# A change to a kernel

A Trainium2 kernel in raw Bass. Each change is traced through the code before it is run; then its result is given, and at the end why.

## The inputs

From the reference program:

~~~python
D_MODEL = 1024
BATCH = 1
SEQ = 256
DEPTH = 2
DEC_BATCH = 8
DEC_SEQ = 8
PAST_LEN = 2048
PAGE_SIZE = 128
BRANCH_WIDTH = D_MODEL // 2
N_BRANCH = 3
LRU_WIDTH = BRANCH_WIDTH
LRU_BLOCKS = 8
LRU_BLOCK = LRU_WIDTH // LRU_BLOCKS
CONV_WIDTH = 4
LRU_C = 8.0
MLA_HEADS = 8
QK_NOPE = 64
QK_ROPE = 32
QK_HEAD = QK_NOPE + QK_ROPE
V_HEAD = BRANCH_WIDTH // MLA_HEADS
Q_LORA = D_MODEL // 4
KV_LORA = D_MODEL // 4
ROPE_THETA = 10000.0
Q_BLOCK = 128
ATTN_SCALE = QK_HEAD ** -0.5
CHUNK = 128
SGU_WIDTH = BRANCH_WIDTH
SGU_GROUPS = 4
SGU_GROUP_DIM = SGU_WIDTH // SGU_GROUPS
D_FF = ((8 * D_MODEL + 3 * 256 - 1) // (3 * 256)) * 256
EPS = 1e-6
NEG_INF = -1e30
OFF_CQ = LRU_WIDTH
OFF_CKV = OFF_CQ + Q_LORA
OFF_KPE = OFF_CKV + KV_LORA
OFF_U = OFF_KPE + QK_ROPE
OFF_V = OFF_U + SGU_WIDTH
OFF_G = OFF_V + SGU_WIDTH
IN_WIDTH = OFF_G + N_BRANCH * D_MODEL
kernel_name = 'hybrid_rglru_mla_chunkmlp_decode_step'
~~~

The reference program's inputs, by name, type and shape:

~~~text
x_prompt: float32 [1, 256, 1024]
x_sample: float32 [8, 8, 1024]
cache_kv_latent: float32 [2, 160, 128, 256]
cache_k_rope: float32 [2, 160, 128, 32]
page_table: int32 [8, 16]
state_rglru_h: float32 [2, 8, 512]
state_rglru_conv: float32 [2, 8, 3, 512]
attn_norm: float32 [2, 1024]
w_in: float32 [2, 1024, 5152]
conv_w: float32 [2, 4, 512]
conv_b: float32 [2, 512]
lru_gate_a_w: float32 [2, 8, 64, 64]
lru_gate_a_b: float32 [2, 8, 64]
lru_gate_x_w: float32 [2, 8, 64, 64]
lru_gate_x_b: float32 [2, 8, 64]
lru_lambda: float32 [2, 512]
q_a_norm: float32 [2, 256]
w_uq: float32 [2, 256, 768]
kv_a_norm: float32 [2, 256]
w_ukv: float32 [2, 256, 1024]
q_nope_norm: float32 [2, 64]
q_rope_norm: float32 [2, 32]
k_nope_norm: float32 [2, 64]
k_rope_norm: float32 [2, 32]
sgu_ln_g: float32 [2, 512]
sgu_ln_b: float32 [2, 512]
sgu_w: float32 [2, 4, 128, 128]
sgu_b: float32 [2, 4, 128]
w_branch: float32 [2, 3, 512, 1024]
w_out: float32 [2, 1024, 1024]
ffn_norm: float32 [2, 1024]
w_gate: float32 [2, 1024, 2816]
w_up: float32 [2, 1024, 2816]
w_down: float32 [2, 2816, 1024]
~~~

## The kernel

This version passes the check below. Parts that the changes do not touch are left out, as marked.

~~~python
from contextlib import ExitStack
import numpy as np
import concourse.bass as bass
from concourse import mybir
DEPTH, D, SEQ, NB, NT = 2, 1024, 256, 8, 8
TS = NB * NT
T = SEQ + TS
KT = D // 128
H, DN, DR, DV = 8, 64, 32, 64
HT = H * NT
KVL = 256
PAGE, NPG, PAST, NPHYS = 128, 16, 2048, 160
NF = 2816 // 128
UNIT = 1024
SLOTS = 3
N_A, N_D, N_E, N_F, N_G = 19, 36, 8, 2 * NF, NF
UNITS = N_A + N_D + N_E + N_F + N_G
U_D, U_E, U_F, U_G = N_A, N_A + N_D, N_A + N_D + N_E, N_A + N_D + N_E + N_F
assert UNITS % SLOTS == 0
EPS = 1e-6
SCALE = float((DN + DR) ** -0.5)
# ... lines 22 to 27 stand in the diff
        at[name] = (n, n + width)
        n += width
    return at, n
VEC, NVEC = _columns((("attn_g", 8), ("ffn_g", 8), ("conv_w", 16), ("conv_b", 4), ("ba", 4), ("bx", 4),
                      ("lam", 4), ("qa_g", 2), ("kva_g", 2), ("qn_g", 1), ("kn_g", 1), ("qr_g", 1),
                      ("kr_g", 1), ("ln_g", 4), ("ln_b", 4), ("h0", 4 * NB), ("conv0", 4 * NB * 3)))
CONST, NCONST = _columns((("ident", 128), ("blk64", 128), ("blk32", 128), ("rot", 128), ("sel", 512),
                          ("cos", T), ("sin", T), ("mask", 384)))
BANK_USES = [36, 36, 36, 35, 14, 18, 15, 7]
def build_program(nc, ins, outs):
# ... lines 38 to 40 left out
    def sb(name, shape, dt=f32, on=None):
        return (on or ctx).enter_context(nc.sbuf_tensor(name, shape, dt))
    x = sb("x", [128, KT, T])
    h_hi, h_lo = sb("h_hi", [128, KT, T], f32r), sb("h_lo", [128, KT, T], f32r)
    raw = sb("raw", [128, SLOTS, UNIT])
# ... lines 46 to 53 left out
    table = sb("table", [1, NB * NPG], i32)
# ... lines 55 to 65 left out
    st1.close()
    y1_hi, y1_lo = sb("y1_hi", [128, 4, T], f32r), sb("y1_lo", [128, 4, T], f32r)
    st = ExitStack()
    comb_hi = sb("comb_hi", [128, 2, 2, 320], f32r, on=st)
    comb_lo = sb("comb_lo", [128, 2, 2, 320], f32r, on=st)
    qabs = sb("qabs", [128, 2, NB, HT], on=st)
# ... lines 72 to 81 stand in the diff
    qn = sb("qn", [128, 4, T], on=st2)
    qpe = sb("qpe", [128, 2, T], on=st2)
    st3 = ExitStack()
    tmp8 = sb("tmp8", [128, KT, T], on=st3)
    cq = sb("cq", [128, 2, T], on=st3)
    cq_hi, cq_lo = sb("cq_hi", [128, 2, T], f32r, on=st3), sb("cq_lo", [128, 2, T], f32r, on=st3)
    ge = sb("ge", [128, 4, T], on=st3)
    wgate = sb("wgate", [128, 2, 4, 128], on=st3)
    wsp = sb("wsp", [128, 4, 128], on=st3)
    wss = sb("wss", [TS, 4, TS], on=st3)
    sbias = sb("sbias", [128, 4, T], on=st3)
# ... lines 93 to 111 stand in the diff
    sraw = sb("sraw", [128, 2, NPG, 128], on=st4)
    prob = sb("prob", [128, NPG, HT], on=st4)
    kss = sb("kss", [128, 2, NPG, H], on=st4)
    m1 = sb("m1", [128, HT], on=st4)
    snp = sb("snp", [TS, HT], on=st4)
    mx = sb("mx", [HT, 1 + HT + 2], on=st4)
    page = [sb(f"page{i}", [128, NPG, PGW], on=st4) for i in (1, 0)][::-1]
    st4.close()
    st.close()
    st5 = ExitStack()
# ... lines 122 to 131 left out
    PS = ctx.enter_context(nc.psum_tensor("PS", [128, 8, 512], f32))
    eps_t = small[:, 47:48]
    def cst(name):
        return const[:, CONST[name][0]:CONST[name][1]]
    def v(name, i=0, n=1):
        return vec[:, VEC[name][0] + i:VEC[name][0] + i + n]
    def f(t):
        return t.bitcast(f32)
# ... lines 140 to 142 left out
    waits_passed = ctx.enter_context(nc.semaphore("waits_passed"))
    class Signal:
        def __init__(self, name, per_layer, credit=0):
            self.sem = ctx.enter_context(nc.semaphore(name))
            self.per_layer, self.credit = per_layer, credit
        def at(self, l, n):
            return l * self.per_layer + (n + self.credit)
    loaded = Signal("inputs_loaded", 0)
# ... lines 151 to 154 left out
    raw_in = [Signal(f"weights_loaded{s}", 16 * UNITS // SLOTS) for s in range(SLOTS)]
    hi_done = Signal("weights_hi", UNITS)
    lo_done = Signal("weights_lo", UNITS)
    unit_done = Signal("unit_done", UNITS, credit=SLOTS)
# ... lines 159 to 233 left out
    ps_mm = Signal("prompt_scores", H)
    ps_max = Signal("prompt_max", H)
    ps_exp = Signal("prompt_exp", H)
    ps_prob = Signal("prompt_prob", H)
    ps_tr = Signal("prompt_prob_transposed", H)
    ps_pT = Signal("prompt_probT", H)
# ... lines 240 to 246 stand in the diff
    pt_mm = Signal("page_transposed", NPG * NB)
# ... lines 248 to 253 stand in the diff
    pk_ss = Signal("page_norms", NPG * NB)
    s_rs = Signal("seq_rs", NB)
    s_used = Signal("seq_scores_used", NB)
    s_m1 = Signal("seq_page_max", NB)
    s_m1T = Signal("seq_max_transposed", NB)
# ... lines 259 to 262 left out
    s_pv = Signal("seq_pv", NB)
# ... lines 264 to 279 left out
    out_sent = Signal("outputs_sent", 16 * 5)
    y_sent = Signal("y_sent", 0)
    def unit_at(c, i=0, step=0):
        return i * step + c, c % SLOTS, i * (step // SLOTS) + c // SLOTS
# ... lines 284 to 291 stand in the diff
        def last(self, l, b):
            n = self.base[b] + self.inside[b]
            return bank_free[b].at(l, n if self.i is None else self.i * self.step[b] + n)
        def take(self, l, b):
# ... lines 296 to 310 left out
    @block.sync
    def _(sp):
        sp.dma_start(x[:], ins["xT"]).then_inc(loaded.sem, 16)
        sp.dma_start(const[:], ins["consts"]).then_inc(loaded.sem, 16)
# ... lines 315 to 325 stand in the diff
        sp.wait_ge(out_sent.sem, DEPTH * out_sent.per_layer)
    @block.gpsimd
# ... lines 328 to 339 stand in the diff
            pool.dma_start(vec[:], ins["vecs"][bass.ds(l, 1)].rearrange("o p n -> p (o n)")).then_inc(vec_in.sem, 16)
            pool.wait_ge(unit_done.sem, unit_done.at(l, 0))
            pool.sem_inc(waits_passed, 1)
            for t_, n_ in ((wgate, "wgate"), (wsp, "wsp"), (wss, "wss"), (sbias, "sbias")):
                src = ins[n_][bass.ds(l, 1)]
# ... lines 345 to 348 left out
            pool.sem_inc(waits_passed, 1)
            nc.gpsimd.affine_select(out=wsp[:], in_=wsp[:], compare_op=ALU.is_ge, fill=0.0, base=0,
                                    pattern=[[0, 4], [1, 128]], channel_multiplier=-1)
            nc.gpsimd.affine_select(out=wss[:], in_=wss[:], compare_op=ALU.is_ge, fill=0.0, base=0,
                                             pattern=[[0, 4], [1, TS]], channel_multiplier=-1).then_inc(sgu_w.sem, 1)
            pool.wait_ge(kpe_ready.sem, kpe_ready.at(l, 1))
            pool.sem_inc(waits_passed, 1)
            pool.wait_ge(cscaled.sem, cscaled.at(l, 2))
            pool.sem_inc(waits_passed, 1)
            pool.dma_start(outs["lat"][bass.ds(l, 1)].rearrange("o p k t -> p (o k) t"), lat[:]).then_inc(out_sent.sem, 16)
            pool.dma_start(outs["kpe"][bass.ds(l, 1)].rearrange("o p t -> p (o t)"), kpe[0:DR, :]).then_inc(out_sent.sem, 16)
            for n, src in ((0, va), (1, ua)):
                pool.wait_ge(gsq.sem, gsq.at(l, n + 1))
                pool.sem_inc(waits_passed, 1)
# ... lines 363 to 365 left out
                if n == 0:
                    pool.wait_ge(lru_h.sem, lru_h.at(l, 1))
                    pool.sem_inc(waits_passed, 1)
                    pool.dma_start(outs["hlast"][bass.ds(l, 1)].rearrange("o p k t -> p (o k) t"), hlast[:]).then_inc(out_sent.sem, 16)
                    pool.dma_start(outs["convn"][bass.ds(l, 1)].rearrange("o p k b t -> p (o k) b t"), convn[:]).then_inc(out_sent.sem, 16)
            pool.wait_ge(vln.sem, vln.at(l, 1))
            pool.sem_inc(waits_passed, 1)
            pool.dma_start(outs["vrows"][bass.ds(l, 1)].rearrange("o p k t -> p (o k) t"), va[:, :, SEQ:T]).then_inc(out_sent.sem, 16)
            pool.wait_ge(y2_ready.sem, y2_ready.at(l, 1))
            pool.sem_inc(waits_passed, 1)
            pool.wait_ge(y0_ready.sem, y0_ready.at(l, 1))
            pool.sem_inc(waits_passed, 1)
            pool.wait_ge(qpe_ready.sem, qpe_ready.at(l, 1))
            pool.sem_inc(waits_passed, 1)
            pool.wait_ge(out_sent.sem, out_sent.at(l, 80))
            pool.sem_inc(waits_passed, 1)
# ... lines 382 to 394 left out
            pool.sem_inc(waits_passed, 1)
            pat = [[8, NB], [0, H], [1, NT]]
# ... lines 397 to 399 left out
            nc.gpsimd.affine_select(out=snew[:], in_=snew[:], compare_op=ALU.is_ge, fill=MASKED, base=0,
                                                pattern=[[-8, NB], [0, H], [0, NT]], channel_multiplier=1).then_inc(sn_ready.sem, 1)
            pool.wait_ge(abs_ready.sem, abs_ready.at(l, 1))
            pool.sem_inc(waits_passed, 1)
            pool.wait_ge(wk_ready.sem, wk_ready.at(l, 1))
            pool.sem_inc(waits_passed, 1)
            pool.wait_ge(y1p.sem, y1p.at(l, 4))
# ... lines 407 to 415 stand in the diff
                q0 = 0 if par else 288
                for k in range(2):
                    src = qabs[:, k, bass.ds(b, 1), :].rearrange("p o (g c) -> p (o g) c", g=2)
                    nc.gpsimd.tensor_copy(comb_hi[:, k, :, q0:q0 + 32], src)
                pool.drain()
                for k in range(2):
                    src = qabs[:, k, bass.ds(b, 1), :].rearrange("p o (g c) -> p (o g) c", g=2)
# ... lines 423 to 431 stand in the diff
                    s = c % 2
                    src = page[par][:, 4 * c:4 * c + 4, 0:DR].rearrange("p a (o c) -> p a o c", o=1).to_broadcast([128, 4, 2, DR])
                    dst = rope4[:, s].rearrange("p a (o c) -> p a o c", o=4)
# ... lines 435 to 451 stand in the diff
        pe.sem_inc(unit_done.sem, SLOTS)
        for b in range(8):
            pe.sem_inc(bank_free[b].sem, 1)
        pe.wait_ge(loaded.sem, 48)
        pe.wait_ge(consts_set.sem, 2)
        def tiles(out, slot, pairs, first=True, last=True):
            for n, (t, a_hi, a_lo) in enumerate(pairs):
                c = slice(128 * t, 128 * t + 128)
                for m, (w, a) in enumerate(((w_hi, a_hi), (w_hi, a_lo), (w_lo, a_hi))):
                    done = mm(out, w[:, slot, c], a, start=first and n == 0 and m == 0,
                              stop=last and n == len(pairs) - 1 and m == 2)
            return done
        def full_unit(l, u, slot, bank):
            pe.wait_ge(lo_done.sem, lo_done.at(l, u + 1))
            pe.wait_ge(bank_free[bank].sem, banks.take(l, bank))
            tiles(PS[:, bank, 0:T], slot, [(k, h_hi[:, k, :], h_lo[:, k, :]) for k in range(KT)]).then_inc(unit_done.sem, 1)
# ... lines 468 to 477 left out
        def project(l):
# ... lines 479 to 491 left out
            mm(PS[:, 7, 0:T], cst("blk32"), tmp8[:, 4, :], start=True, stop=True).then_inc(cstat.sem, 1)
# ... lines 493 to 496 left out
            mm(PS[:, 4, 0:T], cst("rot"), kpe[:], start=True, stop=True).then_inc(krot_mm.sem, 1)
# ... lines 498 to 500 left out
            for j in range(4):
                pe.wait_ge(conv_done.sem, conv_done.at(l, j + 1))
                for g in range(2):
                    b = 4 + (2 * j + g) % 4
                    pe.wait_ge(bank_free[b].sem, banks.take(l, b))
                    mm(PS[:, b, 0:T], wgate[:, g, j, :], xc[:, j, :], start=True, stop=True).then_inc(lgate_mm.sem, 1)
            pe.wait_ge(clo.sem, clo.at(l, 1))
            for u, ms in ((13, ((0, 1), (1, 2), (2, 3), (3, 0))), (14, ((0, 1), (1, 2)))):
                pe.wait_ge(lo_done.sem, lo_done.at(l, u + 1))
                for m, b in ms:
                    pe.wait_ge(bank_free[b].sem, banks.take(l, b))
                    last = tiles(PS[:, b, 0:T], u % SLOTS, [(2 * m + k, cq_hi[:, k, :], cq_lo[:, k, :]) for k in range(2)])
                    last.then_inc((unit_done if m == len(ms) - 1 else uq_mm).sem, 1)
# ... lines 514 to 534 left out
            for j in range(2):
                pe.wait_ge(bank_free[4 + j].sem, banks.take(l, 4 + j))
                mm(PS[:, 4 + j, 0:T], cst("rot"), qpe[:, j, :], start=True, stop=True).then_inc(qrot_mm.sem, 1)
            pe.wait_ge(vln.sem, vln.at(l, 1))
            for c, b in ((0, 7), (1, 6), (2, 3)):
                n = 128 if c < 2 else TS
                pe.wait_ge(bank_free[b].sem, banks.take(l, b))
                pe.sem_inc(waits_passed, 1)
                for g in range(4):
                    last = nc.tensor.transpose(PS[0:n, b, 128 * g:128 * g + 128], va[:, g, 128 * c:128 * c + n], cst("ident"))
                last.then_inc(vT_mm.sem, 1)
            pe.wait_ge(sgu_w.sem, sgu_w.at(l, 1))
            for g in range(4):
# ... lines 548 to 552 left out
                mm(PS[:, g, SEQ:T], vt(2)[0:TS, 128 * g:128 * g + 128], wss[:, g, :], start=True, stop=True).then_inc(sgu_mm.sem, 1)
        def prepare_attention(l):
# ... lines 555 to 584 left out
            pe.sem_inc(waits_passed, 1)
            for k in range(2):
                last = nc.tensor.transpose(PS[0:TS, 3, 128 * k:128 * k + 128], lat[:, k, SEQ:T], cst("ident"))
# ... lines 588 to 600 left out
        def prompt_attention(l):
# ... lines 602 to 610 left out
            for h in range(H):
# ... lines 612 to 616 left out
                for i in range(3):
                    last = nc.tensor.transpose(PS[:, b, 128 * i:128 * i + 128], sp_[:, h % 2, 128 * i:128 * i + 128], cst("ident"))
                last.then_inc(ps_tr.sem, 1)
                ob = 4 + (h // 2) % 2
                if h % 2 == 0:
                    pe.wait_ge(bank_free[ob].sem, banks.take(l, ob))
                pe.wait_ge(vp_ready.sem, vp_ready.at(l, 2))
                pe.wait_ge(ps_pT.sem, ps_pT.at(l, h + 1))
                o = PS[64 * (h % 2):64 * (h % 2) + 64, ob, :]
# ... lines 626 to 655 stand in the diff
        def seq_max(l, b, par):
            pe.wait_ge(s_m1.sem, s_m1.at(l, b + 1))
            pe.sem_inc(waits_passed, 1)
            nc.tensor.transpose(PS[0:HT, 6 + par, 260:388], m1[:], cst("ident")).then_inc(s_m1T.sem, 1)
        def seq_spread(l, b, par):
            pe.wait_ge(s_diag.sem, s_diag.at(l, b + 1))
            pe.sem_inc(waits_passed, 1)
            mm(PS[:, 6 + par, 388:388 + HT], ones[0:HT, :], mx[:, 1:1 + HT], start=True, stop=True).then_inc(s_mb.sem, 1)
        def seq_values(l, b, par):
            pe.wait_ge(s_exp.sem, s_exp.at(l, b + 1))
            pe.sem_inc(waits_passed, 1)
            o = PS[0:HT, 6 + par, 0:KVL + 2]
            for p in range(NPG):
                mm(o, prob[:, p, :], page[par][:, p, DR:PGW], start=p == 0, stop=False)
            mm(o, snew_of(b), latnew[:], start=False, stop=True).then_inc(s_pv.sem, 1)
        def snew_of(b):
            return snp[:]
        def seq_transpose(l, b, par):
            pe.wait_ge(s_o.sem, s_o.at(l, b + 1))
            pe.sem_inc(waits_passed, 1)
            for k in range(2):
# ... lines 677 to 697 stand in the diff
                pe.wait_ge(bank_free[b].sem, banks.last(l, b))
# ... lines 699 to 709 stand in the diff
            seq_values(l, b, 1)
            seq_transpose(l, b, 1)
            pe.wait_ge(s_done.sem, s_done.at(l, NB))
            pe.wait_ge(pk_s.sem, pk_s.at(l, NB * NPG))
            for j in range(4):
                for h in (2 * j, 2 * j + 1):
                    for k in range(2):
                        last = mm(PS[64 * (h % 2):64 * (h % 2) + 64, j, 0:TS], wv[:, k, 64 * h:64 * h + 64],
                                  olatT[:, k, h, :], start=k == 0, stop=k == 1)
                last.then_inc(yv_mm.sem, 1)
        y_tiles = [(y0_hi, y0_lo), (y1_hi, y1_lo), (y2_hi, y2_lo)]
        def merge(l):
# ... lines 722 to 725 left out
            pe.sem_inc(waits_passed, 1)
            body = [0, 1, 2, 3, 0, 1] + [2, 3, 0, 1, 2, 3]
            with pe.Fori(0, 4) as i:
# ... lines 729 to 731 left out
                for o in range(6):
                    n, b = o % 3, body[6 + o]
                    u, slot = i * 9 + (U_D + 6 + o // 2), (U_D + 6 + o // 2) % SLOTS
                    if o % 2 == 0:
                        pe.wait_ge(lo_done.sem, lo_done.at(l, u + 1))
# ... lines 737 to 739 left out
                    last.then_inc((unit_done if o % 2 else proj_mm).sem, 1)
                banks.leave(4)
        def ffn(l):
            for m in range(KT):
                pe.wait_ge(lo_done.sem, lo_done.at(l, U_E + m + 1))
# ... lines 745 to 747 left out
                tiles(PS[:, m % 4, 0:T], (U_E + m) % SLOTS, [(k, mg_hi[:, k, :], mg_lo[:, k, :]) for k in range(KT)]).then_inc(unit_done.sem, 1)
            norm(l, 1, tmpf)
            pe.wait_ge(h_ready.sem, h_ready.at(l, 8))
            pe.sem_inc(waits_passed, 1)
# ... lines 752 to 758 left out
            def down(u, k, slot, first=False, last=False):
                pe.wait_ge(lo_done.sem, lo_done.at(l, u + 1))
                pe.wait_ge(hid.sem, hid.at(l, k + 1))
                for m in range(KT):
# ... lines 763 to 765 left out
                    if m == KT - 1:
                        ins_.then_inc(unit_done.sem, 1)
# ... lines 768 to 787 left out
    def _(act):
        def A(out, in_, func, **kw):
            return nc.scalar.activation(out, in_, func, **kw)
        def release(b):
            act.drain().then_inc(bank_free[b].sem, 1)
        def split(l, c, i=0, step=0):
            u, s, filled = unit_at(c, i, step)
            act.wait_ge(raw_in[s].sem, raw_in[s].at(l, filled * 16 + 16))
            act.wait_ge(unit_done.sem, unit_done.at(l, u - SLOTS + 1))
            A(w_hi[:, s, :], raw[:, s, :], ACT.Copy).then_inc(hi_done.sem, 1)
# ... lines 798 to 801 left out
        def norm(l, n, tmp):
# ... lines 803 to 814 left out
            for j in range(4):
                act.wait_ge(ht_ready.sem, ht_ready.at(l, 4 * n + j + 1))
                A(h_hi[:, 2 * j:2 * j + 2, :], tmp[:, 2 * j:2 * j + 2, :], ACT.Copy).then_inc(hh_ready.sem, 1)
        def evac(l, u, bank, dst, sq):
            act.wait_ge(unit_done.sem, unit_done.at(l, u + 1))
# ... lines 820 to 824 left out
        def project(l):
# ... lines 826 to 839 left out
            for u, bank in ((5, 1), (6, 2), (7, 3), (8, 0)):
# ... lines 841 to 853 left out
                if u == 6:
# ... lines 855 to 859 left out
                    A(lat_hi[:], lat[:], ACT.Copy).then_inc(chi.sem, 1)
# ... lines 861 to 871 left out
            for m, bank in ((0, 1), (1, 2), (2, 3), (3, 0)):
                if m < 3:
                    act.wait_ge(uq_mm.sem, uq_mm.at(l, m + 1))
                else:
                    act.wait_ge(unit_done.sem, unit_done.at(l, 14))
# ... lines 877 to 881 left out
            for m, bank in ((0, 1), (1, 2)):
                if m < 1:
                    act.wait_ge(uq_mm.sem, uq_mm.at(l, 4))
                else:
                    act.wait_ge(unit_done.sem, unit_done.at(l, 15))
# ... lines 887 to 907 left out
            rs(tmp8[:, 4:6, :], PS[:, 4:6, 0:T], DR).then_inc(qrs.sem, 1)
# ... lines 909 to 925 left out
            A(y0_hi[:], ti[:], ACT.Copy).then_inc(y0h.sem, 1)
# ... lines 927 to 931 left out
            for c, b in ((0, 7), (1, 6), (2, 3)):
                n = 128 if c < 2 else TS
                act.wait_ge(vT_mm.sem, vT_mm.at(l, c + 1))
                A(vt(c)[0:n, :], PS[0:n, b, :], ACT.Copy).then_inc(vT.sem, 1)
# ... lines 936 to 939 left out
            A(y2_hi[:], va[:], ACT.Copy).then_inc(y2h.sem, 1)
        def prepare_attention(l):
            act.wait_ge(y0_ready.sem, y0_ready.at(l, 1))
            act.wait_ge(attw_in.sem, attw_in.at(l, 48))
            A(comb_hi[:, :, :, 32:288], wk_raw[:], ACT.Copy).then_inc(wk_hi.sem, 1)
# ... lines 945 to 955 left out
            for c in range(2):
                act.wait_ge(vp_mm.sem, vp_mm.at(l, c + 1))
                A(vp[:, c, :], PS[:, c, :], ACT.Copy).then_inc(vp_ready.sem, 1)
# ... lines 959 to 966 left out
            A(latnew[:, KVL:], ones[0:TS, 0:2], ACT.Copy).then_inc(latnew_ready.sem, 1)
# ... lines 968 to 972 left out
        def prompt_attention(l):
# ... lines 974 to 980 left out
            for h in range(H):
                if h + 1 < H:
# ... lines 983 to 985 left out
                    act.wait_ge(ps_pv.sem, ps_pv.at(l, h - 1))
                A(pT[:, h % 2, :], PS[:, 2 + h % 2, 0:384], ACT.Copy).then_inc(ps_pT.sem, 1)
                release(2 + h % 2)
                if h % 2:
# ... lines 990 to 1000 stand in the diff
        def seq_exp(l, b):
# ... lines 1002 to 1032 stand in the diff
                act.wait_ge(yv_mm.sem, yv_mm.at(l, j + 1))
                A(y1_hi[:, j, SEQ:T], PS[:, j, 0:TS], ACT.Copy).then_inc(yvh.sem, 1)
        def merge(l):
            with act.Fori(0, 4) as i:
                for j in range(9):
                    split(l, U_D + j + 2, i, 9)
                    if j < 6:
                        act.wait_ge(unit_done.sem, unit_done.at(l, i * 9 + (U_D + j + 1)))
# ... lines 1041 to 1045 left out
                    if j in (7, 8):
                        m = j - 7
                        act.wait_ge(mg_sum.sem, mg_sum.at(l, i * 2 + (m + 1)))
                        A(mg_hi[:, bass.ds(i * 2 + m, 1), :].rearrange("p o t -> p (o t)"), acc[:, m, :], ACT.Copy).then_inc(mgh.sem, 1)
        def ffn(l):
# ... lines 1051 to 1059 left out
            for j in range(4):
                act.wait_ge(ht_ready.sem, ht_ready.at(l, 4 + j + 1))
                A(h_hi[:, 2 * j:2 * j + 2, :], tmpf[:, 2 * j:2 * j + 2, :], ACT.Copy).then_inc(hh_ready.sem, 1)
            def hidden(fi, c, i, step, bank, s):
                u = i * step + c
                split(l, c + 2, i, step)
                act.wait_ge(unit_done.sem, unit_done.at(l, u + 1))
# ... lines 1067 to 1070 left out
                A(dst, fhd[:, s, :], ACT.Copy).then_inc(ff_h.sem, 1)
# ... lines 1072 to 1081 left out
        act.wait_ge(loaded.sem, 48)
# ... lines 1083 to 1090 left out
    def _(dve):
        V = nc.vector
        def release(b):
            dve.drain().then_inc(bank_free[b].sem, 1)
        def split(l, c, i=0, step=0):
            u, s, _ = unit_at(c, i, step)
            dve.wait_ge(hi_done.sem, hi_done.at(l, u + 1))
            V.tensor_tensor(w_lo[:, s, :], raw[:, s, :], f(w_hi[:, s, :]), ALU.subtract).then_inc(lo_done.sem, 1)
        def lo(out, whole, hi_):
            return V.tensor_tensor(out, whole, f(hi_), ALU.subtract)
        def over(t, n, at=1):
# ... lines 1102 to 1270 left out
        def prepare_attention(l):
            dve.wait_ge(wk_hi.sem, wk_hi.at(l, 1))
            lo(comb_lo[:, :, :, 32:288], wk_raw[:], comb_hi[:, :, :, 32:288]).then_inc(wk_ready.sem, 1)
# ... lines 1274 to 1292 left out
            V.tensor_copy(snew[:].rearrange("p b (h t) -> p h b t", h=H),
                                       PS[0:TS, 2, :].rearrange("p (h b t) -> p h b t", h=H, b=NB)).then_inc(sn_copied.sem, 1)
            release(2)
        def prompt_attention(l):
# ... lines 1297 to 1306 left out
            for h in range(H):
# ... lines 1308 to 1314 left out
                V.tensor_scalar_mul(sp_[:, s, 128:384], sp_[:, s, 128:384], cols[:, 7:8]).then_inc(ps_prob.sem, 1)
# ... lines 1316 to 1322 left out
        def page_lo(l, b, p):
            dve.wait_ge(pt_hi.sem, pt_hi.at(l, b * NPG + (p + 1)))
            lo(lt_lo[:, p % 2, :], PS[:, 4 + p % 2, 0:256], lt_hi[:, p % 2, 0:256]).then_inc(pt_lo.sem, 1)
        def nope(par):
            return sraw[:, par, :, 0:HT].rearrange("p a (h t) -> p a h t", h=H)
        def scaled_scores(l, b, par):
# ... lines 1329 to 1331 left out
        def add_rotary(l, b, par):
            dve.drain()
            V.tensor_tensor(prob[:], prob[:], sraw[:, par, :, HT:2 * HT], ALU.add).then_inc(s_used.sem, 1)
        def of_seq(t, b):
            return t[:, b, :] if isinstance(b, int) else t[:, bass.ds(b, 1), :].rearrange("p o c -> p (o c)")
        def page_max(l, b, par):
# ... lines 1338 to 1340 left out
            V.tensor_tensor(m1[0:TS, :], m1[0:TS, :], of_seq(snew, b), ALU.max).then_inc(s_m1.sem, 1)
        def row_max(l, b, par):
# ... lines 1343 to 1345 left out
            V.tensor_scalar_mul(mx[:, 1:1 + HT], cst("ident")[0:HT, 0:HT], mx[:, 0:1]).then_inc(s_diag.sem, 1)
        def shift(l, b, par):
            dve.wait_ge(s_mb.sem, s_mb.at(l, b + 1))
            mb = PS[:, 6 + par, 388:388 + HT]
            V.tensor_tensor(prob[:], prob[:], over(mb, NPG), ALU.subtract)
            V.tensor_tensor(snp[:], of_seq(snew, b), mb[0:TS], ALU.subtract).then_inc(s_sub.sem, 1)
        def normalise(l, b, par):
            dve.wait_ge(s_pv.sem, s_pv.at(l, b + 1))
            V.reciprocal(mx[:, 1 + HT:2 + HT], PS[0:HT, 6 + par, KVL:KVL + 1])
            dve.drain()
            V.tensor_scalar_mul(olat[:], PS[0:HT, 6 + par, 0:KVL], mx[:, 1 + HT:2 + HT]).then_inc(s_o.sem, 1)
        def keep(l, b, par):
            dve.wait_ge(s_oT.sem, s_oT.at(l, b + 1))
            for k in range(2):
# ... lines 1360 to 1384 stand in the diff
                dve.wait_ge(yvh.sem, yvh.at(l, j + 1))
                lo(y1_lo[:, j, SEQ:T], PS[:, j, 0:TS], y1_hi[:, j, SEQ:T]).then_inc(y1_ready.sem, 1)
        def merge(l):
            with dve.Fori(0, 4) as i:
                for j in range(9):
# ... lines 1390 to 1392 left out
                    for o in {6: (0, 1), 7: (2, 3), 8: (4, 5)}[j]:
                        m, n, b = o // 3, o % 3, (2, 3, 0, 1, 2, 3)[o]
                        if o % 2:
                            dve.wait_ge(unit_done.sem, unit_done.at(l, i * 9 + (U_D + j + 1)))
# ... lines 1397 to 1410 left out
                    if j in (7, 8):
                        m = j - 7
                        dve.wait_ge(mgh.sem, mgh.at(l, i * 2 + (m + 1)))
                        lo(mg_lo[:, bass.ds(i * 2 + m, 1), :].rearrange("p o t -> p (o t)"), acc[:, m, :],
                                 mg_hi[:, bass.ds(i * 2 + m, 1), :].rearrange("p o t -> p (o t)")).then_inc(mg.sem, 1)
        def ffn(l):
            for m in range(KT):
                split(l, U_E + m + 2)
                dve.wait_ge(unit_done.sem, unit_done.at(l, U_E + m + 1))
# ... lines 1420 to 1422 left out
            def hidden(fi, c, i, step, gb, ub, s):
# ... lines 1424 to 1429 left out
                dve.wait_ge(unit_done.sem, unit_done.at(l, u + 2))
# ... lines 1431 to 1435 left out
                else:
                    lo(hid_lo[:, bass.ds(fi, 1), :].rearrange("p o t -> p (o t)"), fhd[:, s, :],
                              hid_hi[:, bass.ds(fi, 1), :].rearrange("p o t -> p (o t)")).then_inc(hid.sem, 1)
# ... lines 1439 to 1447 left out
            for m in range(KT):
                if m < KT - 1:
                    dve.wait_ge(down_mm.sem, down_mm.at(l, m + 1))
                else:
                    dve.wait_ge(unit_done.sem, unit_done.at(l, UNITS))
# ... lines 1453 to 1455 left out
        dve.wait_ge(loaded.sem, 48)
        dve.wait_ge(consts_set.sem, 2)
        dve.sem_inc(x_ready.sem, KT)
        dve.sem_inc(h_ready.sem, 1)
        dve.sem_inc(mg_sum.sem, 1)
# ... lines 1461 to 1532 left out
def _layout(p):
    L = range(DEPTH)
    ukv = p["w_ukv"].reshape(DEPTH, 2, 128, H, DN + DV)
    cache = np.concatenate([p["cache_k_rope"], p["cache_kv_latent"]], -1).reshape(DEPTH * NPHYS, PAGE, DR + KVL)
# ... lines 1537 to 1554 left out
def kernel(**inputs):
# ... lines 1556 to 1560 left out
    ins = {k: nc.dram_tensor("in_" + k, list(a.shape), mybir.dt.from_np(a.dtype), kind="ExternalInput").ap() for k, a in arrays.items()}
# ... lines 1562 to 1576 left out
~~~

## The check

Each version is built for the chip and then run in the instruction-level simulator with its race detector on. The run must end, and the outputs must be finite and agree with the reference within bounds. A version can fail by a data race, a semaphore race, a deadlock, NaN or inf, wrong values, a read of memory that it has not written, or a refusal by the build. The simulator fills memory that was never written with NaN and refuses most reads of bytes that still belong to an earlier tile.

## Change 1, to the kernel above

~~~diff
--- before.py
+++ after.py
@@ -22,6 +22,7 @@
 GELU_C = float(np.sqrt(2.0 / np.pi))
 PGW = DR + KVL + 2
 MASKED = -1e30
+TAIL_RS, TAIL_MAX, TAIL_SPREAD, TAIL_EXP, TAIL_VALUES, TAIL_TRANSPOSE = 0, 4, 6, 7, 9, 12
 def _columns(parts):
     at, n = {}, 0
     for name, width in parts:
@@ -72,10 +73,9 @@
     q128 = sb("q128", [128, NB, HT], f32r, on=st)
     latnew = sb("latnew", [TS, KVL + 2], on=st)
     snew = sb("snew", [TS, NB, HT], on=st)
-    olatT = sb("olatT", [128, 2, H, TS], on=st)
-    olat = sb("olat", [HT, KVL], on=st)
     wv = sb("wv", [128, 2, H * DV], on=st)
     st2 = ExitStack()
+    sp_ = sb("sp_", [128, 2, 384], on=st2)
     lat = sb("lat", [128, 2, T], on=st2)
     lat_hi, lat_lo = sb("lat_hi", [128, 2, T], f32r, on=st2), sb("lat_lo", [128, 2, T], f32r, on=st2)
     kpe = sb("kpe", [128, T], on=st2)
@@ -93,19 +93,24 @@
     rt = sb("rt", [128, 2, T], on=st3)
     st3.close()
     st3 = ExitStack()
-    wk_raw = sb("wk_raw", [128, 2, 2, 256], on=st3)
+    over_wkT = ExitStack()
+    pT = sb("pT", [128, 2, 384], on=over_wkT)
+    pst = sb("pst", [128, 2, 8], on=over_wkT)
+    over_wkT.close()
     wkT = sb("wkT", [128, 4, 256], on=st3)
+    under_kT = ExitStack()
+    wk_raw = sb("wk_raw", [128, 2, 2, 256], on=under_kT)
+    under_kT.close()
     kT = sb("kT", [128, 4, T], on=st3)
     ksq = sb("ksq", [128, 4, T], on=st3)
     vp = sb("vp", [128, 2, H * DV], on=st3)
-    sp_ = sb("sp_", [128, 2, 384], on=st3)
-    pT = sb("pT", [128, 2, 384], on=st3)
-    pst = sb("pst", [128, 2, 8], on=st3)
     qz = sb("qz", [128, H, T], on=st3)
     qpz = sb("qpz", [128, H, T], on=st3)
     st3.close()
     st2.close()
     st4 = ExitStack()
+    olatT = sb("olatT", [128, 2, H, TS], on=st4)
+    olat = sb("olat", [HT, KVL], on=st4)
     lt_hi, lt_lo = sb("lt_hi", [128, 2, 384], f32r, on=st4), sb("lt_lo", [128, 2, 256], f32r, on=st4)
     ksqp = sb("ksqp", [128, 2, 512], on=st4)
     rope4 = sb("rope4", [128, 2, 4, 128], f32r, on=st4)
@@ -240,7 +245,8 @@
     ps_pv = Signal("prompt_pv", H)
     y1h = Signal("y1_hi_prompt", 4)
     y1p = Signal("y1_prompt", 4)
-    page_in = [Signal(f"pages_loaded{i}", 16 * NPG * NB // 2) for i in range(2)]
+    page_in = [[Signal(f"pages_loaded{i}_{c}", 16 * 4 * NB // 2) for c in range(4)] for i in range(2)]
+    p_free = Signal("prompt_buffers_free", 1)
     r4h = Signal("page_rotary_hi", 4 * NB)
     r4 = Signal("page_rotary_split", 4 * NB)
     qc = Signal("queries_placed", NB)
@@ -248,6 +254,7 @@
     pt_hi = Signal("page_hi", NPG * NB)
     pt_lo = Signal("page_lo", NPG * NB)
     pk_mm = Signal("page_keys", NPG * NB)
+    pk_rot = Signal("page_rotary_scores", NPG * NB)
     pk_sq = Signal("page_squared", NPG * NB)
     pk_s = Signal("page_scores_copied", NPG * NB)
     pk_r = Signal("page_rotary_copied", NPG * NB)
@@ -284,8 +291,10 @@
     tmp8_flat = tmp8[:].rearrange("p k t -> p (k t)")
     def vt(c):
         return tmp8_flat[:, 512 * c:512 * c + 512]
-    def seq_of(t, b, n=1):
-        return t[:, bass.ds(b * n, n)]
+    def pages_in(b, par):
+        return (b - par) * (2 * 16) + 4 * 16
+    def first_pages(b, p):
+        return isinstance(b, int) and b == 0 and p < 2
     class Banks:
         def __init__(self):
             self.base, self.inside, self.i, self.step = [0] * 8, [0] * 8, None, None
@@ -315,11 +324,34 @@
         sp.dma_start(table[:], ins["page_table"]).then_inc(loaded.sem, 16)
         for s in range(SLOTS):
             sp.dma_start(raw[:, s, :], ins["stream"][s]).then_inc(raw_in[s].sem, 16)
-        with sp.Fori(0, DEPTH * UNITS // SLOTS - 1) as g:
-            for s in range(SLOTS):
-                sp.wait_ge(lo_done.sem, g * SLOTS + (s + 1))
-                sp.dma_start(raw[:, s, :], ins["stream"][bass.ds(g * SLOTS + (s + SLOTS), 1)].rearrange(
-                    "o p n -> p (o n)")).then_inc(raw_in[s].sem, 16)
+        def stream(l, first, groups):
+            with sp.Fori(0, groups) as g:
+                for s in range(SLOTS):
+                    sp.wait_ge(lo_done.sem, l * UNITS + (g * SLOTS + (first * SLOTS + s + 1)))
+                    sp.dma_start(raw[:, s, :], ins["stream"][bass.ds(l * UNITS + (g * SLOTS + (first * SLOTS + s + SLOTS)), 1)].rearrange(
+                        "o p n -> p (o n)")).then_inc(raw_in[s].sem, 16)
+        def load_pages(l, b, par):
+            for p in range(NPG):
+                at = sp.value_load(table[0:1, bass.ds(b * NPG + p, 1)], min_val=0, max_val=NPHYS - 1)
+                sp.dma_start(page[par][:, p, 0:DR + KVL],
+                             ins["cache"][bass.ds(l * NPHYS + at, 1)].rearrange("o p n -> p (o n)")
+                             ).then_inc(page_in[par][p // 4].sem, 16)
+        def layer(l, groups):
+            stream(l, 0, 1)
+            sp.wait_ge(unit_done.sem, unit_done.at(l, 0))
+            load_pages(l, 0, 0)
+            stream(l, 1, 6)
+            sp.wait_ge(p_free.sem, p_free.at(l, 1))
+            load_pages(l, 1, 1)
+            with sp.Fori(1, NB // 2) as i:
+                for par in range(2):
+                    sp.wait_ge(s_pv.sem, s_pv.at(l, i * 2 + (par - 1)))
+                    load_pages(l, i * 2 + par, par)
+            stream(l, 7, groups)
+        sp.wait_ge(loaded.sem, 48)
+        with sp.Fori(0, DEPTH - 1) as l:
+            layer(l, UNITS // SLOTS - 7)
+        layer(DEPTH - 1, UNITS // SLOTS - 8)
         sp.wait_ge(x_ready.sem, (DEPTH * 2 + 1) * KT)
         sp.dma_start(outs["yT"], x[:]).then_inc(y_sent.sem, 16)
         sp.wait_ge(y_sent.sem, 16)
@@ -328,12 +360,6 @@
     def _(pool):
         nc.gpsimd.memset(ones[:], 1.0).then_inc(consts_set.sem, 1)
         pool.wait_ge(loaded.sem, 48)
-        def load_pages(l, b, par):
-            for p in range(NPG):
-                at = pool.value_load(table[0:1, bass.ds(b * NPG + p, 1)], min_val=0, max_val=NPHYS - 1)
-                pool.dma_start(page[par][:, p, 0:DR + KVL],
-                               ins["cache"][bass.ds(l * NPHYS + at, 1)].rearrange("o p n -> p (o n)")
-                               ).then_inc(page_in[par].sem, 16)
         with pool.Fori(0, DEPTH) as l:
             pool.wait_ge(h_ready.sem, h_ready.at(l, 0))
             pool.sem_inc(waits_passed, 1)
@@ -407,9 +433,8 @@
             pool.sem_inc(waits_passed, 1)
             for i in range(2):
                 nc.gpsimd.memset(page[i][:, :, DR + KVL:PGW], 1.0)
-            load_pages(l, 0, 0)
-            load_pages(l, 1, 1)
-            def sequence(b, par, first_pair, last=False):
+            pool.drain().then_inc(p_free.sem, 1)
+            def sequence(b, par, first_pair):
                 if not first_pair:
                     pool.wait_ge(pk_mm.sem, pk_mm.at(l, (b - 1) * NPG))
                     pool.sem_inc(waits_passed, 1)
@@ -423,9 +448,9 @@
                     last_ = nc.gpsimd.tensor_tensor(comb_lo[:, k, :, q0:q0 + 32], src,
                                                     f(comb_hi[:, k, :, q0:q0 + 32]), ALU.subtract)
                 last_.then_inc(qc.sem, 1)
-                pool.wait_ge(page_in[par].sem, page_in[par].at(l, ((b - par) // 2 + 1) * 16 * NPG if isinstance(b, int) else (b - par) * (8 * NPG) + 16 * NPG))
-                pool.sem_inc(waits_passed, 1)
                 for c in range(4):
+                    pool.wait_ge(page_in[par][c].sem, page_in[par][c].at(l, pages_in(b, par)))
+                    pool.sem_inc(waits_passed, 1)
                     if c >= 2 or not (isinstance(b, int) and b == 0):
                         pool.wait_ge(pt_mm.sem, pt_mm.at(l, b * NPG + (4 * c - 4)))
                         pool.sem_inc(waits_passed, 1)
@@ -435,17 +460,11 @@
                     nc.gpsimd.tensor_copy(dst[:, :, 0:2, :], src).then_inc(r4h.sem, 1)
                     pool.drain()
                     nc.gpsimd.tensor_tensor(dst[:, :, 2:4, :], src, f(dst[:, :, 0:2, :]), ALU.subtract).then_inc(r4.sem, 1)
-                if not (isinstance(b, int) and b == 0) and not last:
-                    pool.wait_ge(s_pv.sem, s_pv.at(l, b))
-                    pool.sem_inc(waits_passed, 1)
-                    load_pages(l, b + 1, 1 - par)
             sequence(0, 0, True)
             sequence(1, 1, True)
-            with pool.Fori(1, NB // 2 - 1) as i:
+            with pool.Fori(1, NB // 2) as i:
                 sequence(2 * i, 0, False)
                 sequence(2 * i + 1, 1, False)
-            sequence(NB - 2, 0, False)
-            sequence(NB - 1, 1, False, last=True)
     @block.tensor
     def _(pe):
         mm = nc.tensor.matmul
@@ -626,30 +645,35 @@
                 mm(o[:, 0:256], vp[:, 0, 64 * h:64 * h + 64], pT[:, h % 2, 0:256], start=True, stop=False)
                 mm(o[:, 128:256], vp[:, 1, 64 * h:64 * h + 64], pT[:, h % 2, 256:384], start=False, stop=True).then_inc(ps_pv.sem, 1)
         def transposes(l, b, p, par):
-            tb, s = 4 + p % 2, p % 2
-            if not (isinstance(b, int) and b == 0 and p < 2):
+            s = p % 2
+            if not first_pages(b, p):
                 pe.wait_ge(pt_lo.sem, pt_lo.at(l, b * NPG + (p - 1)))
                 pe.wait_ge(pt_hi.sem, pt_hi.at(l, b * NPG + (p - 1)))
-                pe.wait_ge(pk_r.sem, pk_r.at(l, b * NPG + (p - 1)))
-            pe.wait_ge(r4.sem, r4.at(l, b * 4 + (p // 4 + 1)))
+            if p % 4 == 0:
+                pe.wait_ge(page_in[par][p // 4].sem, page_in[par][p // 4].at(l, pages_in(b, par)))
+                pe.wait_ge(r4.sem, r4.at(l, b * 4 + (p // 4 + 1)))
             for k in range(2):
-                nc.tensor.transpose(PS[:, tb, 128 * k:128 * k + 128], page[par][:, p, DR + 128 * k:DR + 128 * k + 128], cst("ident"))
-            nc.tensor.transpose(PS[:, tb, 256:384], f(rope4[:, (p // 4) % 2, p % 4, :]), cst("ident")).then_inc(pt_mm.sem, 1)
-        def keys(l, b, p, par):
+                nc.tensor.transpose(PS[:, 4 + s, 128 * k:128 * k + 128], page[par][:, p, DR + 128 * k:DR + 128 * k + 128], cst("ident"))
+            nc.tensor.transpose(PS[:, 4 + s, 256:384], f(rope4[:, (p // 4) % 2, p % 4, :]), cst("ident")).then_inc(pt_mm.sem, 1)
+        def keys(l, b, p, par, between):
             s = p % 2
             pe.wait_ge(pt_hi.sem, pt_hi.at(l, b * NPG + (p + 1)))
             pe.wait_ge(pt_lo.sem, pt_lo.at(l, b * NPG + (p + 1)))
             if p == 0:
                 pe.wait_ge(qc.sem, qc.at(l, b + 1))
-            if not (isinstance(b, int) and b == 0 and p < 2):
+            if not (isinstance(b, int) and b == 0 and p == 0):
+                pe.wait_ge(pk_r.sem, pk_r.at(l, b * NPG + p))
+            if not first_pages(b, p):
                 pe.wait_ge(pk_s.sem, pk_s.at(l, b * NPG + (p - 1)))
-            mm(PS[:, 4 + s, 384:448], lt_hi[:, s, 256:384], q128_of(b), start=True, stop=True)
+            mm(PS[:, 6 + par, 320:384], lt_hi[:, s, 256:384], q128_of(b), start=True, stop=True).then_inc(pk_rot.sem, 1)
             c0 = 0 if par else 32
             for k in range(2):
                 for n, (a, w) in enumerate(((lt_hi, comb_hi), (lt_hi, comb_lo), (lt_lo, comb_hi))):
                     for g in range(2):
                         last = mm(PS[:, 2 * s + g, c0:c0 + 288], a[:, s, 128 * k:128 * k + 128], w[:, k, g, c0:c0 + 288],
                                   start=k == 0 and n == 0, stop=k == 1 and n == 2)
+                if k == 0:
+                    between()
             last.then_inc(pk_mm.sem, 1)
         def q128_of(b):
             return q128[:, bass.ds(b, 1), :].rearrange("p o c -> p (o c)") if not isinstance(b, int) else q128[:, b, :]
@@ -677,21 +701,21 @@
                 last = nc.tensor.transpose(PS[:, 6 + par, 260 + 64 * k:324 + 64 * k], olat[:, 128 * k:128 * k + 128],
                                            cst("ident")[0:HT, 0:HT])
             last.then_inc(s_oT.sem, 1)
-        def sequence(l, b, par, tail):
-            pe.wait_ge(page_in[par].sem, page_in[par].at(l, (b // 2 + 1) * 16 * NPG if isinstance(b, int) else (b - par) * (8 * NPG) + 16 * NPG))
-            transposes(l, b, 0, par)
-            transposes(l, b, 1, par)
+        def sequence(l, b, par, tail=True, last=False):
             for p in range(NPG):
-                keys(l, b, p, par)
-                if p + 2 < NPG:
-                    transposes(l, b, p + 2, par)
-                if tail and p == 3:
+                def two_pages_on():
+                    if p + 2 < NPG:
+                        transposes(l, b, p + 2, par)
+                    elif not last:
+                        transposes(l, b + 1, p + 2 - NPG, 1 - par)
+                keys(l, b, p, par, two_pages_on)
+                if tail and p == TAIL_MAX:
                     seq_max(l, b - 1, 1 - par)
-                if tail and p == 5:
+                if tail and p == TAIL_SPREAD:
                     seq_spread(l, b - 1, 1 - par)
-                if tail and p == 9:
+                if tail and p == TAIL_VALUES:
                     seq_values(l, b - 1, 1 - par)
-                if tail and p == 12:
+                if tail and p == TAIL_TRANSPOSE:
                     seq_transpose(l, b - 1, 1 - par)
         def pages(l):
             for b in range(8):
@@ -699,11 +723,13 @@
             pe.wait_ge(sn_ready.sem, sn_ready.at(l, 1))
             pe.wait_ge(latnew_ready.sem, latnew_ready.at(l, 1))
             pe.wait_ge(q128_ready.sem, q128_ready.at(l, 1))
-            sequence(l, 0, 0, False)
-            sequence(l, 1, 1, True)
-            with pe.Fori(1, NB // 2) as i:
-                sequence(l, 2 * i, 0, True)
-                sequence(l, 2 * i + 1, 1, True)
+            transposes(l, 0, 0, 0)
+            transposes(l, 0, 1, 0)
+            sequence(l, 0, 0, tail=False)
+            with pe.Fori(0, NB // 2 - 1) as i:
+                sequence(l, 2 * i + 1, 1)
+                sequence(l, 2 * i + 2, 0)
+            sequence(l, NB - 1, 1, last=True)
             b = NB - 1
             seq_max(l, b, 1)
             seq_spread(l, b, 1)
@@ -990,11 +1016,8 @@
                     act.wait_ge(ps_pv.sem, ps_pv.at(l, h + 1))
                     A(y1_hi[:, h // 2, 0:SEQ], PS[:, 4 + (h // 2) % 2, 0:SEQ], ACT.Copy).then_inc(y1h.sem, 1)
         def page_hi(l, b, p):
-            s = p % 2
             act.wait_ge(pt_mm.sem, pt_mm.at(l, b * NPG + (p + 1)))
-            if not (isinstance(b, int) and b == 0 and p < 2):
-                act.wait_ge(pk_mm.sem, pk_mm.at(l, b * NPG + (p - 1)))
-            A(lt_hi[:, s, :], PS[:, 4 + s, 0:384], ACT.Copy).then_inc(pt_hi.sem, 1)
+            A(lt_hi[:, p % 2, :], PS[:, 4 + p % 2, 0:384], ACT.Copy).then_inc(pt_hi.sem, 1)
         def seq_rs(l, b, par):
             act.wait_ge(pk_ss.sem, pk_ss.at(l, b * NPG + NPG))
             rs(kss[:, par], kss[:, par], DN).then_inc(s_rs.sem, 1)
@@ -1002,31 +1025,34 @@
             act.wait_ge(s_sub.sem, s_sub.at(l, b + 1))
             A(prob[:], prob[:], ACT.Exp, scale=SCALE)
             A(snp[:], snp[:], ACT.Exp, scale=SCALE).then_inc(s_exp.sem, 1)
-        def sequence(l, b, par, tail):
+        def sequence(l, b, par, tail=True, last=False):
             q0 = 0 if par else 288
-            page_hi(l, b, 0)
-            if tail:
-                seq_rs(l, b - 1, 1 - par)
             if not (isinstance(b, int) and b < 2):
                 act.wait_ge(s_used.sem, s_used.at(l, b - 1))
             for p in range(NPG):
                 s = p % 2
-                if p + 1 < NPG:
-                    page_hi(l, b, p + 1)
                 act.wait_ge(pk_mm.sem, pk_mm.at(l, b * NPG + (p + 1)))
-                if not (isinstance(b, int) and b == 0 and p < 2):
+                if p + 2 < NPG:
+                    page_hi(l, b, p + 2)
+                elif not last:
+                    page_hi(l, b + 1, p + 2 - NPG)
+                if not first_pages(b, p):
                     act.wait_ge(pk_ss.sem, pk_ss.at(l, b * NPG + (p - 1)))
                 A(ksqp[:, s, :].rearrange("p (g c) -> p g c", g=2), PS[:, 2 * s:2 * s + 2, 32:288], ACT.Square).then_inc(pk_sq.sem, 1)
                 A(sraw[:, par, p, 0:HT].rearrange("p (g c) -> p g c", g=2), PS[:, 2 * s:2 * s + 2, q0:q0 + 32], ACT.Copy).then_inc(pk_s.sem, 1)
-                if tail and p == 7:
+                if tail and p == TAIL_RS:
+                    seq_rs(l, b - 1, 1 - par)
+                if tail and p == TAIL_EXP:
                     seq_exp(l, b - 1)
         def pages(l):
             act.wait_ge(y1p.sem, y1p.at(l, 4))
-            sequence(l, 0, 0, False)
-            sequence(l, 1, 1, True)
-            with act.Fori(1, NB // 2) as i:
-                sequence(l, 2 * i, 0, True)
-                sequence(l, 2 * i + 1, 1, True)
+            page_hi(l, 0, 0)
+            page_hi(l, 0, 1)
+            sequence(l, 0, 0, tail=False)
+            with act.Fori(0, NB // 2 - 1) as i:
+                sequence(l, 2 * i + 1, 1)
+                sequence(l, 2 * i + 2, 0)
+            sequence(l, NB - 1, 1, last=True)
             seq_rs(l, NB - 1, 1)
             seq_exp(l, NB - 1)
             for j in range(4):
@@ -1360,25 +1386,29 @@
                 last = V.tensor_copy(olatT[:, k, :, bass.ds(b * NT, NT)],
                                      PS[:, 6 + par, 260 + 64 * k:324 + 64 * k].rearrange("p (h t) -> p h t", h=H))
             last.then_inc(s_done.sem, 1)
-        TAIL = {0: scaled_scores, 1: add_rotary, 2: page_max, 4: row_max, 6: shift, 10: normalise, 13: keep}
-        def sequence(l, b, par, tail):
-            page_lo(l, b, 0)
+        TAIL = {TAIL_RS: scaled_scores, TAIL_RS + 1: add_rotary, TAIL_RS + 2: page_max, TAIL_MAX: row_max,
+                TAIL_SPREAD: shift, TAIL_VALUES: normalise, TAIL_TRANSPOSE: keep}
+        def sequence(l, b, par, tail=True, last=False):
             for p in range(NPG):
                 s = p % 2
-                if p + 1 < NPG:
-                    page_lo(l, b, p + 1)
-                dve.wait_ge(pk_mm.sem, pk_mm.at(l, b * NPG + (p + 1)))
-                V.tensor_copy(sraw[:, par, p, HT:2 * HT], PS[:, 4 + s, 384:448]).then_inc(pk_r.sem, 1)
+                dve.wait_ge(pk_rot.sem, pk_rot.at(l, b * NPG + (p + 1)))
+                V.tensor_copy(sraw[:, par, p, HT:2 * HT], PS[:, 6 + par, 320:384]).then_inc(pk_r.sem, 1)
+                if p + 2 < NPG:
+                    page_lo(l, b, p + 2)
+                elif not last:
+                    page_lo(l, b + 1, p + 2 - NPG)
                 dve.wait_ge(pk_sq.sem, pk_sq.at(l, b * NPG + (p + 1)))
                 V.tensor_reduce(kss[:, par, p, :], ksqp[:, s, :].rearrange("p (h c) -> p h c", h=H), AX.X, ALU.add).then_inc(pk_ss.sem, 1)
-                if tail and p in TAIL:
-                    TAIL[p](l, b - 1, 1 - par)
+                if tail and p - 1 in TAIL:
+                    TAIL[p - 1](l, b - 1, 1 - par)
         def pages(l):
-            sequence(l, 0, 0, False)
-            sequence(l, 1, 1, True)
-            with dve.Fori(1, NB // 2) as i:
-                sequence(l, 2 * i, 0, True)
-                sequence(l, 2 * i + 1, 1, True)
+            page_lo(l, 0, 0)
+            page_lo(l, 0, 1)
+            sequence(l, 0, 0, tail=False)
+            with dve.Fori(0, NB // 2 - 1) as i:
+                sequence(l, 2 * i + 1, 1)
+                sequence(l, 2 * i + 2, 0)
+            sequence(l, NB - 1, 1, last=True)
             for step in TAIL.values():
                 step(l, NB - 1, 1)
             for j in range(4):
~~~

### Trace

1. Hunks in order.
 - Constants `TAIL_*` are added.
 - SBUF: `olatT` and `olat` move from `st` to `st4`; `sp_` moves to `st2`; `pT`/`pst` overlay `wkT`; `wk_raw` overlays `kT`.
 - Signals: `page_in` becomes eight semaphores; `p_free` and `pk_rot` are new.
 - SP takes over the page loads, between parts of the weight stream. Pool loses them.
 - PE: rotary scores move from bank 4+s, 384:448, to bank 6+par, 320:384. Transposes run two pages ahead, across sequences, inside the key group.
 - ACT and DVE follow the new lookahead; tail steps shift.

2. SBUF, bytes per partition from the base of `st2`.
 - `st2` = 3072 + 3·2560 + 1280 + 5120 + 2560 = 19712.
 - First `st3` = 10240+2560+5120+5120+4096+2048+1024+5120+2560 = 37888, ending at 57600.
 - Second `st3` = 4096+5120+5120+4096+10240+10240 = 38912, ending at 58624.
 - `st4` before the pages = 4096+1024+3072+2048+4096+4096+16384+4096+1024+256+256+268 = 40716. `page1` is 40736 to 59296 and `page0` is 59296 to 77856, because the list builds page 1 first.
 - `page0` therefore starts 672 bytes above anything in `st2`/`st3`. `olatT`/`olat` leave `st` and enter `st4`, so the top does not grow.

3. Is `page0` free when SP loads it early? `sp.wait_ge(unit_done.sem, unit_done.at(l, 0))` is l·129+3, and the credit of 3 makes that all units of earlier layers. PE has then finished its last reads of the `st5` operands, which covers those overlays; the closing DVE lines of `ffn` are partly left out. `page1` does overlap `qz`/`qpz`, but its load waits for `p_free`, raised by `pool.drain()` after Pool's wait `y1p.at(l, 4)`, which follows the last prompt products.

4. Does Pool's memset of columns 288:290 race with SP's early DMA into `page0`? The DMA writes `0:DR + KVL`, columns 0:288, so no byte is shared. PE reads columns 288:290 in `seq_values`, after `r4`, which Pool raises after that memset and its drain.

5. Do the overlays clash?
 - `pT` (3072) plus `pst` (64) fits in the 4096 bytes of `wkT`. `pT` is written after `ps_tr` and `pst` presumably after the first scores, both late on PE's queue; the reads of `wkT` are in left-out lines.
 - `wk_raw` is read by ACT and by DVE (`wk_ready`) to make `comb_hi`/`comb_lo`. The writer of `kT` is left out, so no fault is derived there.
 - `olatT` covers `sp_` and part of `lat`. Its first write is `keep` for sequence 0, which follows `y1p`, and Pool earlier waited `out_sent.at(l, 80)` for the output DMA of `lat`.

6. Weight stream. UNITS = 129, or 43 groups. Layer 0 runs 1+6+36 = 43 groups and layer 1 runs 1+6+35 = 42: 85, as before. `stream(l, 1, 6)` ends waiting for lo_done of unit 20. Merge starts its splits at `U_D + j + 2` = 21, so units 19 and 20 belong to earlier phases and do not depend on the pages. Group 6 loads units 21 to 23; the rest come after the page loads, before merge needs them. No cycle through SP appears.

7. Page semaphores. Each chunk gets 4·16 = 64 per sequence; `pages_in` gives 64 for b=0 and 1, 128 for b=2 and 3, 256 for b=6 and 7, equal to the per-layer 256. The Trainium skill warns that increments of DMAs sharing a semaphore can mix; here every wait is for the full 64 of its batch. The next batch waits `s_pv.at(l, i * 2 + (par - 1))`: for b=2 that is 1, sequence 0's values done. PE passed its own `page_in` waits by then, and Pool's through `r4`. Thus old waits and new increments are ordered.

8. Is the rotary bank protected? `keys` waits `pk_r.at(l, b * NPG + p)`, so page p−1's copy is finished before bank 6+par is rewritten. The Trainium skill makes a PE write against a DVE read of one bank and quadrant an error even at disjoint columns, so the tail matters too. The tail of b−1 uses bank 6+(1−par). At b+1, p=0, PE needs `pk_r` of (b+1)·16, and DVE's last copy of b comes after `keep` at p=13. DVE is a strict FIFO, so that bank is quiet.

9. Can the transpose inside the key group destroy its sums? Keys accumulate in banks 2s and 2s+1; `between()` writes bank 4+s. A `first_mm` clears one bank only, and rotary and tail use banks 6 and 7. The groups survive.

10. Removed waits. `page_hi` lost its `pk_mm` wait, but ACT's loop now waits `pk_mm` b·16+p+1 directly before `page_hi(p + 2)`, which reuses page p's slot. `page_lo(p + 2)` follows that `pt_hi`, which frees `lt_lo`. `transposes` lost `pk_r` because rotary left bank 4+s; `pt_hi` and `pt_lo` at b·16+p−1 cover page p−2. For b=1, p=0 that is 15, page 14 of sequence 0: right.

11. Deadlock, middle sequence.
 - p=0: ACT `seq_rs`. DVE p=1, 2, 3: scores, rotary, maximum, giving `s_m1`.
 - PE after keys(4): `seq_max`; DVE p=5: `row_max`. PE after keys(6): `seq_spread`; DVE p=7: `shift`.
 - ACT p=7 raises `pk_sq` before waiting `s_sub`, so DVE can reach `shift`.
 - PE after keys(9): `seq_values`, DVE p=10; PE after keys(12): transpose, DVE p=13.
 - Lookahead at p=14 needs pages of b+1, loaded after `s_pv` of b−1, raised at p=9. Pool's rope4 for b+1, c=0 needs pt_mm (b+1)·16−4, pages through 11: already done.

12. Ends. `Fori(0, 3)` runs b=1 to 6, then b=7 with `last=True`, so transposes total 128 per layer. For b=1 in the loop, `s_used.at(l, 0)` is already met. The TAIL dictionary keys 0,1,2,4,6,9,12 stay distinct and ordered; DVE's +1 reaches 13, below 16.

13. Build rules. SP waits `loaded` 48 before reading `table`; a plain HWDGE load of 128 partitions is legal. The register demand of `value_load` cannot be counted from these lines.

14. Weighing: no fault was derived. The riskiest access is the early `page0` DMA, closed by `unit_done.at(l, 0)` and the 672-byte gap; next is the rotary bank, closed by the `pk_r` wait. The unseen writer of `kT` is the residue. A pass is forecast.

Verdict before the run: it passes the check (chance of passing: 82 in 100).

### Result

The version passed the check.

## Why change 1 passed

A near version failed with a data race:

~~~text
PsumBankConflict: PSUM bank conflict (core 0): Activation READ(PS) and the earlier DVE READ(PS) both use PSUM bank 0, partitions 0-31, and nothing orders them: the earlier instruction is DVE instruction #213 and engine Activation is only synchronized with DVE instructions through #211.
Prior Instruction I-9316 : DVE TensorCopy wait:S[page_keys]>=R[DVE_tmp_9307] out=[dt.float32@sraw_set+64:[[4096, 128], [1, 64]]] in=[dt.float32@PS_set+320:[[4096, 128], [1, 64]]]  update:S[page_rotary_copied]++1
[cut]
~~~

From that version to this one:

~~~diff
--- before.py
+++ after.py
@@ -255,4 +255,5 @@
     pt_lo = Signal("page_lo", NPG * NB)
     pk_mm = Signal("page_keys", NPG * NB)
+    pk_rot = Signal("page_rotary_scores", NPG * NB)
     pk_sq = Signal("page_squared", NPG * NB)
     pk_s = Signal("page_scores_copied", NPG * NB)
@@ -661,8 +662,9 @@
             if p == 0:
                 pe.wait_ge(qc.sem, qc.at(l, b + 1))
+            if not (isinstance(b, int) and b == 0 and p == 0):
+                pe.wait_ge(pk_r.sem, pk_r.at(l, b * NPG + p))
             if not first_pages(b, p):
                 pe.wait_ge(pk_s.sem, pk_s.at(l, b * NPG + (p - 1)))
-                pe.wait_ge(pk_r.sem, pk_r.at(l, b * NPG + (p - 1)))
-            mm(PS[:, 2 * s, 320:384], lt_hi[:, s, 256:384], q128_of(b), start=True, stop=True)
+            mm(PS[:, 6 + par, 320:384], lt_hi[:, s, 256:384], q128_of(b), start=True, stop=True).then_inc(pk_rot.sem, 1)
             c0 = 0 if par else 32
             for k in range(2):
@@ -1390,6 +1392,6 @@
             for p in range(NPG):
                 s = p % 2
-                dve.wait_ge(pk_mm.sem, pk_mm.at(l, b * NPG + (p + 1)))
-                V.tensor_copy(sraw[:, par, p, HT:2 * HT], PS[:, 2 * s, 320:384]).then_inc(pk_r.sem, 1)
+                dve.wait_ge(pk_rot.sem, pk_rot.at(l, b * NPG + (p + 1)))
+                V.tensor_copy(sraw[:, par, p, HT:2 * HT], PS[:, 6 + par, 320:384]).then_inc(pk_r.sem, 1)
                 if p + 2 < NPG:
                     page_lo(l, b, p + 2)
~~~

The easiest place to break is the new home of the rotary scores. ACT reads banks 2s and 2s+1 after `pk_mm` for `ACT.Square` and the `sraw` copy. DVE copies the rotary scores with no wait that orders it against those reads.

The near version wrote `PS[:, 2 * s, 320:384]`. Its DVE copy and an ACT read then shared bank 0. The message prints the DVE copy at `PS_set+320`, waiting on `page_keys`; ACT was synchronized only through #211 and the copy is #213. The ACT instruction is cut, likely the Square or the `sraw` copy. Disjoint columns do not help: by message and skill page alike, two engines on one bank and quadrant conflict, reads included.

Here the scores go to `PS[:, 6 + par, 320:384]`, which ACT does not touch in the printed page loop. `pk_rot` signals them, and `pe.wait_ge(pk_r.sem, pk_r.at(l, b * NPG + p))` keeps PE from rewriting the bank before DVE's copy of the page before. The previous sequence's tail uses `6 + (1 - par)`. At the switch of sequence the same wait needs `(b+1)·16` copies, and the last of them follows `keep` on DVE. The kernel before the change kept the scores in bank 4+s, where `transposes` waited for `pk_r` before ACT's next `page_hi` of that bank.

The trace in hindsight. Step 14 ranked the early `page0` DMA as the riskiest access and the rotary bank second; step 8 closed the rotary bank through the `pk_r` wait and the opposite-parity tail bank. It weighed PE against DVE only; that ACT's reads stay in banks 0 to 5, which the near run shows to matter, was not tested. The recount agrees: 19712, 37888 and 38912 bytes, the 672-byte gap, 43 + 42 = 85 groups, page waits 64 to 256, and 2 + 7·16 + 14 = 128 transposes.

Step 5 rested partly on left-out readers of `wkT` and the writer of `kT`; step 3 on part of `ffn`; step 6 on where units 19 and 20 are split. Step 13 left the registers open. The pass settles these for the build and simulator; a chip run is not run.

To carry over. When a PSUM result moves to another bank, list every engine that touches that bank and quadrant, reads against reads included, and find the wait that orders each pair; disjoint columns do not separate them.
